# A change to a kernel

A Trainium2 kernel in raw Bass. Each change is traced through the code before it is run; then its result is given, and at the end why.

## The inputs

From the reference program:

~~~python
D_MODEL = 2048
BATCH = 1
SEQ = 256
DEPTH = 1
GRID_W = 64
CTX_LEN = 256
MIX_W = D_MODEL
GDN_W = MIX_W // 2
HYENA_W = MIX_W - GDN_W
GDN_HEADS = 8
GDN_HEAD_DIM = GDN_W // GDN_HEADS
GDN_CONV = 5
GDN_CHUNK = 64
HYENA_CONV = 3
HYENA_EMB = 33
HYENA_FILTER_W = 64
HYENA_DECAY_TARGET = 1e-2
HYENA_FAST_PCT = 0.3
HYENA_SLOW_PCT = 1.5
D_FF = ((8 * D_MODEL // 3 + 255) // 256) * 256
EPS = 1e-6
COL_K = 0
COL_V = COL_K + GDN_W
COL_Q = COL_V + GDN_W
COL_BETA = COL_Q + GDN_W
COL_Z = COL_BETA + 4 * GDN_HEADS
COL_HY = COL_Z + GDN_W
IN_COLS = COL_HY + 3 * HYENA_W
kernel_name = "hybrid_gdn_hyena_prefix_dit_block"
~~~

The reference program's inputs, by name, type and shape:

~~~text
x: float32 [1, 256, 2048]
c: float32 [1, 2048]
ctx: float32 [1, 256, 2048]
c_ctx: float32 [2048]
w_mod: float32 [1, 2048, 12288]
b_mod: float32 [1, 12288]
norm_pre_mix: float32 [1, 2048]
norm_post_mix: float32 [1, 2048]
norm_pre_ffn: float32 [1, 2048]
norm_post_ffn: float32 [1, 2048]
w_in: float32 [1, 2048, 7200]
conv_qkv: float32 [1, 5, 3072]
a_log: float32 [1, 2, 8]
dt_bias: float32 [1, 2, 8]
gdn_norm: float32 [1, 128]
conv_hy: float32 [1, 3, 3072]
conv_hy_b: float32 [1, 3072]
filt_w1: float32 [1, 33, 64]
filt_b1: float32 [1, 64]
filt_freq1: float32 [1, 64]
filt_w2: float32 [1, 64, 64]
filt_b2: float32 [1, 64]
filt_freq2: float32 [1, 64]
filt_w3: float32 [1, 64, 64]
filt_b3: float32 [1, 64]
filt_freq3: float32 [1, 64]
filt_w4: float32 [1, 64, 2048]
hyena_bias: float32 [1, 1024]
w_out: float32 [1, 2048, 2048]
w_gate: float32 [1, 2048, 5632]
w_up: float32 [1, 2048, 5632]
w_down: float32 [1, 5632, 2048]
~~~

## The kernel

This version passes the check below. Parts that the changes do not touch are left out, as marked.

~~~python
from contextlib import ExitStack
import numpy as np
import concourse.bass as bass
from concourse import mybir
F32 = mybir.dt.float32
F32R = mybir.dt.float32r
BF16 = mybir.dt.bfloat16
I32 = mybir.dt.int32
ALU = mybir.AluOpType
ACT = mybir.ActivationFunctionType
P = 128
D = 2048
KT_N = D // P
SEQ = 256
TOK = 512
CH = 128
NCHUNK = TOK // CH
HEADS = 8
# ... lines 19 to 31 left out
LEVELS = (1, 2, 4, 8, 16, 32, 64)
# ... lines 33 to 66 left out
    def at(self, t):
        p = next(p for p in reversed(list(self.phases.values())) if t >= p.base)
        return p, (t - p.base) // p.n, (t - p.base) % p.n
# ... lines 70 to 84 left out
        before = sum(1 for t in range(p.base) if self.raw[t] == s)
        return 16 * (before + p.raw.count(s) * i + p.raw[:j + 1].count(s))
def levels_mask():
    i, j = np.arange(CH)[:, None], np.arange(CH)[None, :]
    return np.stack([((i // (2 * s)) == (j // (2 * s))) & ((i // s) % 2 == 1) & ((j // s) % 2 == 0) for s in LEVELS])
def host_constants():
    f = np.float32
# ... lines 92 to 98 stand in the diff
    C, S = np.cos(t * w), np.sin(t * w)
    tile = lambda a: a.astype(f).reshape(2, P, SEQ).transpose(1, 0, 2)
    c["c_dft"] = np.stack([tile(C), tile(S), tile(C.T / SEQ), tile(-S.T / SEQ)], axis=1).copy()
    t32 = np.arange(SEQ, dtype=f)
    t01 = (t32 / f(SEQ - 1)).astype(f)
    bands = (EMB - 1) // 2
    freqs = np.linspace(1e-4, bands - 1, bands, dtype=f)
    ang = (f(2.0 * np.pi / SEQ) * t32[:, None] * freqs[None, :]).astype(f)
    z = np.concatenate([t01[:, None], np.cos(ang), -np.sin(ang)], axis=-1).astype(f)
    c["c_pos"] = z.T.copy()
    hi, lo = np.log(1e-2) / 0.3, np.log(1e-2) / 1.5
    deltas = np.abs(np.linspace(lo, hi, HY_CH, dtype=f))
    win = np.exp(-t01[:, None] * deltas[None, :]).astype(f)
    c["c_win"] = win.reshape(2, P, HY_CH).transpose(1, 0, 2).copy()
    return c
def build(nc, A, out):
    ctx = ExitStack()
    with ctx:
        base0 = (nc.sbuf_base + 63) // 64 * 64
        KB = 1024
        def at(name, kb, shape, dt=F32):
            return nc.alloc_sbuf_tensor_at(name, shape, dt, offset=base0 + int(kb * KB))
        def sem(name):
            return ctx.enter_context(nc.semaphore(name))
        hh = at("h_hi", 0, [P, KT_N, TOK], F32R)
        hl = at("h_lo", 32, [P, KT_N, TOK], F32R)
# ... lines 125 to 135 stand in the diff
        taps = at("taps", 129.125, [P, HEADS, 15])
# ... lines 137 to 143 stand in the diff
        hct = at("hy_taps", 131.625, [P, 12])
        scal = at("scales", 131.75, [P, 2, 2, KT_N])
        mixf = at("mix_f32", 132, [P, HEADS, SEQ])
        x0 = at("hy_x0", 140, [P, HEADS, SEQ])
        utok = at("u_tok", 148, [P, 2, HY_CH])
# ... lines 149 to 151 left out
        cx1 = at("hy_x1", 164.0625, [P, SEQ])
        cvh = at("hy_v", 165.0625, [P, SEQ])
        zs = at("z_silu", 166.0625, [P, SEQ])
        G0_ = 167.0625
        ktok = at("k_tok", G0_, [P, NCHUNK, P])
# ... lines 157 to 166 stand in the diff
        rows = at("mod_rows", 198, [2, TOK])
        mraw = at("w_mod_raw", 0, [P, 8, TILE])
        mpiece = at("w_mod_piece", 201.0625, [P, 2, 512])
        macc = at("w_mod_sum", 205.0625, [P, 512])
        macc_a = at("w_mod_sum_a", 132, [P, 4, 512])
        macc_c = at("w_mod_sum_c", 188, [P, 4, 512])
        mtile = [at(f"w_mod_tile{s}", kb, [P, TILE]) for s, kb in enumerate((168, 176, 184, 192))]
        mtile_b = [at(f"w_mod_tile_b{s}", 88 + 8 * s, [P, TILE]) for s in range(4)]
        mtile_c = [at(f"w_mod_tile_c{s}", 170 + 8 * s, [P, TILE]) for s in range(2)]
        mtile_d = [at(f"w_mod_tile_d{s}", kb, [P, TILE]) for s, kb in enumerate((196, 176))]
# ... lines 177 to 190 left out
        yb = at("y_buf", 164, [P, HEADS, SEQ])
# ... lines 192 to 207 left out
        G = [ctx.enter_context(nc.psum_tensor(f"g{i}", [P, 512], F32)) for i in range(6)]
# ... lines 209 to 217 left out
        src = {"gates": (A["w_gates_t"], 0),
               "head0": (A["w_heads_t"], 0), "heads": (A["w_heads_t"], 7), "out0": (A["w_out_t"], 0), "out": (A["w_out_t"], 2),
               "ffa0": (A["w_ff_t"], 0), "ffa": (A["w_ff_t"], 4), "ffb": (A["w_ff_t"], 24), "down": (A["w_down_t"], 0)}
        DNK = 11
        size = lambda p: DNK * P if p is DN else TILE
        landed = [sem(f"raw_landed{s}") for s in range(RAW_SLOTS)]
        hi_ready, lo_ready, w_used = sem("w_hi_ready"), sem("w_lo_ready"), sem("w_tile_used")
        c_in, consts_in, x_in, aux_in, res_in, stored = sem("c_in"), sem("consts_in"), sem("x_in"), sem("aux_in"), sem("res_in"), sem("stored")
        cs_ready, cs_act, xsq_done, xsum_done, xn_done = sem("c_ready"), sem("c_act"), sem("x_squared"), sem("x_summed"), sem("x_normed")
        xsq_used = sem("x_sq_used")
        mod_landed = [sem(f"mod_landed{s}") for s in range(8)]
        mod_used, rows_out, rows_t, mod_cols = sem("mod_tile_used"), sem("mod_rows_out"), sem("mod_rows_t"), sem("mod_cols")
        mtile_landed, mtile_done = [sem(f"mod_late_landed{s}") for s in range(4)], sem("mod_late_tile_done")
        piece_landed = [sem(f"mod_piece_landed{s}") for s in range(2)]
        piece_scaled, piece_done, macc_used = (sem("mod_piece_scaled"), sem("mod_piece_done"), sem("mod_sum_used"))
        scal_ready, hx_ready, h_hi, h_lo = sem("scales_ready"), sem("h_ctx_scaled"), sem("h_hi_ready"), sem("h_lo_ready")
# ... lines 234 to 250 stand in the diff
        PIECES = (1, 2, 3, 5, 6, 9, 10, 13, 14, 17, 18, 19, 21, 22, 23, 25)
        HOP_SLOT = (0, 3, 4, 6, 7, 8, 9, 10, 11, 12, 13, 14, 15, 16, 17, 18, 19, 19, 20, 20, 21, 21, 22, 22, 23, 23, 24, 27)
        VI, AI, CI = ({n: k for k, n in enumerate(x)} for x in (VS, AS, CS))
        def wait_conv(e, h, name):
            e.wait_ge(conv_st, h * len(CS) + (CI[name] + 1))
        def wait_dve(e, h, name):
            e.wait_ge(dve_st, h * len(VS) + (VI[name] + 1))
        def wait_act(e, h, name):
            e.wait_ge(act_st, h * len(AS) + (AI[name] + 1))
        def wait_hop(e, h, k):
            e.wait_ge(hop_done, h * HOPS + (k + 1))
        def bc(a, n=P):
            return a.unsqueeze(2).broadcast_to([a.shape[0], a.shape[1], n])
# ... lines 264 to 269 stand in the diff
            e.drain()
            for _ in range(3):
                e.tensor_tensor(t, y, y, ALU.mult)
                e.drain()
                e.scalar_tensor_tensor(out=t, in0=t, scalar=-0.5, in1=x, op0=ALU.mult, op1=ALU.mult)
# ... lines 275 to 278 left out
        def split_hi(e, p, i, j):
            e.wait_ge(landed[p.raw[j]], st.landed(p, i, j))
            e.copy(whi[p.split[j]][:, :size(p)], raw[p.raw[j]][:, :size(p)]).then_inc(hi_ready, 1)
# ... lines 282 to 294 left out
        def mm3(e, o, s, kk, xh, xl, first, last):
            a, b = whi[s][:, kk * P:(kk + 1) * P], wlo[s][:, kk * P:(kk + 1) * P]
# ... lines 297 to 300 left out
        def mod_column_sum(pe, done, n, sums, bank):
            pe.wait_ge(done, n)
# ... lines 303 to 306 left out
        def gdn_pe(pe, h, k):
            last = None
            both = ((0, "f"), (1, "b"))
            if k == 0:
                wait_conv(pe, h, "q")
                wait_dve(pe, h, "hv")
                for c in range(NCHUNK):
                    pe.transpose(G[0][:, c * P:(c + 1) * P], silu[0][:, c // 2, (c % 2) * P:(c % 2 + 1) * P], IDN)
                for c in range(NCHUNK):
                    pe.transpose(G[1][:, c * P:(c + 1) * P], silu[1][:, c // 2, (c % 2) * P:(c % 2 + 1) * P], IDN)
                for c in range(2):
                    pe.transpose(G[2][:, c * P:(c + 1) * P], silu[2][:, 0, c * P:(c + 1) * P], IDN)
                for d in range(2):
                    for c in range(NCHUNK):
                        last = pe.matmul(G[3 + d][:, c * P:(c + 1) * P], gst[:, d, c:c + 1].broadcast_to([P, P]),
                                         TRI[d], start=True, stop=True)
            elif k == 1:
                wait_dve(pe, h, "norm")
# ... lines 325 to 331 stand in the diff
                for c in range(NCHUNK):
                    pe.matmul(G[5][:, c * P:(c + 1) * P], kT[:, c], kT[:, c], start=True, stop=True)
# ... lines 334 to 359 stand in the diff
                    c = ORDER[d][n]
                    if what == 0:
# ... lines 362 to 383 stand in the diff
            else:
                last.then_inc(hop_done, 1)
        def head_piece(pe, p, i, h, slot):
            j, q = slot // 4, slot % 4
            n = TOK if j < 2 else SEQ
            if q == 0:
# ... lines 390 to 393 left out
                elif j == 1 and not first:
                    pe.wait_ge(evac, 8 * h)
                elif j >= 2:
# ... lines 397 to 409 left out
        def filter_pe(pe, slot):
# ... lines 411 to 437 left out
            elif slot == 25:
                pe.wait_ge(evac, 8 * HEADS)
                pe.wait_ge(hya, 11)
                transform_u(pe, 0)
        def gates_pe(pe, slot):
# ... lines 443 to 447 left out
            elif slot == 3:
# ... lines 449 to 451 left out
                pe.matmul(G[2][:, 0:64], ONES, gt[:, :, :], start=True, stop=True).then_inc(gates_t, 1)
# ... lines 453 to 471 left out
        def _(pe):
# ... lines 473 to 567 left out
            with pe.Fori(0, DN.iters) as i:
                for j in range(8):
# ... lines 570 to 573 left out
                    for kk in range(DNK):
                        k = (j % 4) * DNK + kk
                        lo = flo[0][:, k] if k < 12 else flo[1][:, k - 12]
                        last = mm3(pe, b[:, :SEQ], DN.split[j], kk, fhi[:, k], lo, k == 0, k == FF_T - 1)
# ... lines 578 to 581 left out
        def mod_piece(act, n, q, acc):
            act.wait_ge(piece_landed[q % 2], 128 * n + 16 * (q // 2 + 1))
            act.activation(acc if q == 0 else mpiece[:, q % 2], mpiece[:, q % 2], ACT.Copy,
                           scale=cvec[:, 2, 2 * q:2 * q + 1]).then_inc(piece_scaled, 1)
        def gdn_act(act, h, k):
            def done(ins, name):
                ins.then_inc(act_st, 1)
# ... lines 589 to 627 stand in the diff
                act.wait_ge(hyd, (slot + 1) // 2)
                act.activation(fm[:, 0], fm[:, 1], ACT.Sin).then_inc(hya, 1)
            elif 16 <= slot < 24:
                q = slot - 16
                part, ft, n = q // 4, (q // 2) % 2, q % 2
                act.wait_ge(hyp, 12 + q)
                act.copy(kri[:, part, ft, n * 512:(n + 1) * 512], O[q % 2][:, :]).then_inc(hya, 1)
        @block.scalar
        def _(act):
            act.dma_start(cvec[:, 0], A["c_t"]).then_inc(c_in, 16)
            act.dma_start(sq[:], A["c_sq"]).then_inc(c_in, 16)
            act.wait_ge(c_in, 32)
            act.activation(cvec[:, 1], cvec[:, 0], ACT.Tanh, scale=0.5).then_inc(cs_act, 1)
            for k in range(0, KT_N, 4):
                act.dma_start(xc[:, k:k + 4], A["xc_t"][:, k:k + 4]).then_inc(x_in, 16)
            act.dma_start(levf[:], A["c_lev"]).then_inc(consts_in, 16)
            act.dma_start(vec[:], A["norms_t"]).then_inc(consts_in, 16)
            act.dma_start(bmod[:], A["b_mod_t"]).then_inc(consts_in, 16)
            act.dma_start(taps[:], A["conv_qkv_t"]).then_inc(consts_in, 16)
            act.dma_start(hytaps[:, :, 0:9], A["conv_hy_t"]).then_inc(consts_in, 16)
            act.dma_start(hytaps[:, :, 9:12], A["conv_hy_b_t"]).then_inc(consts_in, 16)
            act.dma_start(small[32:48, 0:1], A["a_log_t"]).then_inc(consts_in, 16)
            act.dma_start(small[32:48, 1:2], A["dt_bias_t"]).then_inc(consts_in, 16)
            act.dma_start(small[:, 2:3], A["gdn_norm_t"]).then_inc(consts_in, 16)
            act.dma_start(small[:, 3:4], A["gdn_norm_t"]).then_inc(consts_in, 16)
            def rows_evac(m, u, i):
# ... lines 654 to 656 left out
                act.copy(rows[:], O[u][0:2, :]).then_inc(rows_out, 1)
            for u in range(2):
                rows_evac(u, u, 0)
            for k in range(KT_N):
# ... lines 661 to 664 left out
                act.activation(xsq[:, k % 2], xc[:, k], ACT.Square).then_inc(xsq_done, 1)
# ... lines 666 to 672 left out
            for k0 in range(0, KT_N, 4):
                for k in range(k0, k0 + 4):
                    act.activation(xc[:, k, 0:SEQ], xc[:, k, 0:SEQ], ACT.Identity, bias=modc[:, 0, k:k + 1],
                                   scale=scal[:, 0, 0, k:k + 1])
                act.drain()
                for k in range(k0, k0 + 4):
                    act.wait_ge(hx_ready, k + 1)
                    act.copy(hh[:, k], xc[:, k]).then_inc(h_hi, 1)
# ... lines 681 to 690 left out
            act.activation(gb[32:48, 1], gb[32:48, 1], ACT.Ln, bias=1.0).then_inc(gates_act, 1)
            def evac_tile(p, i, h, j):
# ... lines 693 to 697 left out
                elif j == 3 and not first:
                    wait_dve(act, h - 1, "zs")
                elif j and j != 3:
                    wait_conv(act, h, (None, "k", "v", None, "q", "x1", "xv")[j])
                if j < 2:
                    act.copy(pre[:, :, 2:2 + SEQ], o[:, :].rearrange("p (s n) -> p s n", s=2)).then_inc(evac, 1)
                elif j == 3:
                    act.copy(zbuf[:], o[:, :SEQ]).then_inc(evac, 1)
                else:
                    act.copy(pre[:, 0, 2:2 + SEQ], o[:, :SEQ]).then_inc(evac, 1)
            def conv_tanh(h, j):
                wait_conv(act, h, ("ck", "cv", "cq")[j])
                n = silu[j].shape[1]
                act.activation(pre[:, 0:n, 2:2 + SEQ], silu[j][:], ACT.Tanh, scale=0.5).then_inc(tanh_st, 1)
            def gates_act2():
                act.wait_ge(gates_dve, 4)
                act.activation(tabs[:, 4:6], tabs[:, 4:6], ACT.Exp)
                act.activation(tabs[:, 3], tabs[:, 2], ACT.Exp).then_inc(gates_act, 1)
            def head_act(p, i, h, g):
# ... lines 717 to 739 left out
                if g is not None:
                    wait_dve(act, g, "mix")
                if h is not None:
                    act.wait_ge(uh_t, h + 1)
                    act.copy(utok[:, :, bass.ds(h * P, P)], O[1][:, 0:SEQ].rearrange("p (t n) -> p t n", t=2)).then_inc(evac, 1)
# ... lines 745 to 749 left out
            act.copy(mh[:, 0:8], mixf[:]).then_inc(hya, 1)
            act.wait_ge(hyd, 24)
            act.copy(mh[:, 8:16], yb[:]).then_inc(hya, 1)
            act.sem_inc(wo_free, 2)
            def out_act(p, i, m0):
                for j in range(2):
# ... lines 756 to 760 left out
                    act.activation(osq[:, j], O[j][:, :SEQ], ACT.Square).then_inc(wo_sq, 1)
# ... lines 762 to 766 left out
            for k in range(KT_N):
# ... lines 768 to 772 left out
                act.activation(osq[:, k % 2], xres[:, k], ACT.Square).then_inc(s2_sq, 1)
            for k in range(KT_N):
                act.wait_ge(h2_f, k + 1)
                act.activation(h2h[:, k], h2f[:, k], ACT.Identity, bias=modc[:, 0, 48 + k:49 + k]).then_inc(h2_hi, 1)
            act.sem_inc(ff_act, 2)
            def ff_act_(p, i, m0):
                for u in range(2):
# ... lines 780 to 784 left out
                    act.copy(fhi[:, bass.ds(m, 1), :], fa[:, u:u + 1]).then_inc(ff_hi, 1)
# ... lines 786 to 791 left out
            def dn_act(i):
                for j in range(8):
                    refill(act, split_hi, DN, i, j)
                    if j % 4 == 3:
                        act.copy(dn[:, bass.ds(2 * i + j // 4, 1), :], O[j // 4][:, :SEQ].unsqueeze(1)).then_inc(dn_free, 1)
            with act.Fori(0, DN.iters - 1) as i:
                dn_act(i)
            dn_act(DN.iters - 1)
            act.drain()
            for k in range(KT_N):
# ... lines 802 to 809 stand in the diff
            view = lambda t: pre[..., t:t + w]
            if bias is None:
                last = e.tensor_scalar(dst, view(0), taps_of(0), None, mulv)
            else:
                last = e.tensor_scalar(dst, view(0), taps_of(0), bias, mulv, addv)
            for t in range(1, n):
                e.drain()
                last = e.scalar_tensor_tensor(out=dst, in0=view(t), scalar=taps_of(t), in1=dst, op0=mulv, op1=addv)
# ... lines 818 to 820 left out
        def mod_tile(v, t, raw_, count, acc):
            for kk in range(4):
                k = 4 * (t % 4) + kk
                c = cvec[:, 2, 2 * k:2 * k + 1]
                part = raw_[:, kk * 512:(kk + 1) * 512]
                if kk == 0:
# ... lines 827 to 829 left out
                else:
                    last = v.scalar_tensor_tensor(out=acc, in0=part, scalar=c, in1=acc, op0=mulv, op1=addv)
                if kk == 3:
                    last.then_inc(mtile_done, 1)
                v.drain()
        def modulation(v, n, chunks, count, bank):
# ... lines 836 to 844 stand in the diff
            both = ((0, "f"), (1, "b"))
            if k == -1:
                v.tensor_copy(hvv.rearrange("p t c d -> p (t c) d").unsqueeze(3),
                              tabs[:].rearrange("p t c (d h) -> p (t c) d h", d=2)[:, :, :, bass.ds(h, 1)])
                done(v.tensor_copy(gst[:].unsqueeze(3),
                                   gt[:].rearrange("p c (d h) -> p d c h", d=2)[:, :, :, bass.ds(h, 1)]))
                wait_act(v, h, "tz")
                done(v.scalar_tensor_tensor(out=zs[:], in0=zs[:], scalar=1.0, in1=zbuf[:], op0=addv, op1=mulv))
            elif k == 0:
                wait_act(v, h, "ss")
                v.tensor_scalar(ss[:, 1], ss[:, 0], 0.25, EPS, mulv, addv)
                v.drain()
                newton(v, ss[:, 2], ss[:, 1], ss[:, 3])
                v.tensor_scalar(ss[:, 1, 0:4], ss[:, 2, 0:4], 0.5, None, mulv)
# ... lines 859 to 924 stand in the diff
                for d, _ in both:
                    c = ORDER[d][n]
                    if n == 0:
                        done(v.tensor_copy(bS[d][:, 1], G[3 * d + 1][:, 0:P]))
                    else:
                        done(v.scalar_tensor_tensor(out=bS[d][:, (n + 1) % 2], in0=bS[d][:, n % 2],
                                                    scalar=hvv[:, E_LAST, c, d:d + 1], in1=G[3 * d + 1][:, 0:P],
# ... lines 932 to 954 stand in the diff
                                            in1=zs[:].unsqueeze(1), op0=mulv, op1=mulv))
        def filter_dve(v, slot):
            if slot in (1, 3, 5):
                l = (slot - 1) // 2
                v.wait_ge(hyp, l + 1)
                v.tensor_scalar(fm[:, 1], O[0][0:FW, 0:SEQ], fv[:, 2 * l:2 * l + 1], fv[:, 2 * l + 1:2 * l + 2], addv, mulv)
                v.drain()
                v.tensor_scalar(fm[:, 2], fm[:, 1], 1 / (2 * np.pi), 12582912.0, mulv, addv)
                v.drain()
                v.tensor_scalar(fm[:, 2], fm[:, 2], 12582912.0, None, subv)
                for c in TWO_PI:
                    v.drain()
                    v.scalar_tensor_tensor(out=fm[:, 1], in0=fm[:, 2], scalar=-c, in1=fm[:, 1], op0=mulv, op1=addv)
                v.drain()
                v.tensor_scalar(fm[:, 1], fm[:, 1], PI_IN, -PI_IN, ALU.min, ALU.max).then_inc(hyd, 1)
            elif 7 <= slot < 15:
# ... lines 971 to 975 left out
                if slot == 10:
                    v.tensor_tensor(filt[0:1, 0, 0:HY_CH], filt[0:1, 0, 0:HY_CH], hb0[:], addv)
                    v.memset(filt[0:1, 0, HY_CH:], 0.0)
                    v.drain()
            elif slot == 15:
# ... lines 981 to 986 left out
        def _(v):
# ... lines 988 to 994 left out
            def mod_columns(m):
                v.wait_ge(rows_t, m + 1)
                v.tensor_tensor(modc[:, :, bass.ds(4 * m, 4)], G[1][:, 0:8].rearrange("p (b q) -> p q b", q=2),
                                bmod[:, bass.ds(4 * m, 4)].unsqueeze(1).broadcast_to([P, 2, 4]), addv).then_inc(mod_cols, 1)
# ... lines 999 to 1020 left out
            for k in range(KT_N):
                v.tensor_scalar(xc[:, k, SEQ:TOK], xc[:, k, SEQ:TOK], scal[:, 1, 0, k:k + 1], modc[:, 1, k:k + 1],
                                mulv, addv).then_inc(hx_ready, 1)
            for k in range(KT_N):
                v.wait_ge(h_hi, k + 1)
                v.tensor_tensor(hl[:, k], xc[:, k], hh[:, k].bitcast(F32), subv).then_inc(h_lo, 1)
# ... lines 1027 to 1037 left out
            def short_conv(h, j):
# ... lines 1039 to 1048 left out
                bias = hct[:, 9 + b:10 + b]
                src_ = pre[:, 0, 1:3 + SEQ]
                if j == 6:
                    conv(v, x0[:, bass.ds(h, 1), :], src_.unsqueeze(1), tap, HW_, bias).then_inc(conv_st, 1)
                elif j == 4:
# ... lines 1054 to 1057 left out
                    conv(v, cx1[:], src_, tap, HW_, bias).then_inc(conv_st, 1)
                else:
                    conv(v, cvh[:], src_, tap, HW_, bias)
# ... lines 1061 to 1063 left out
            def conv_silu(h, j):
                v.wait_ge(tanh_st, 3 * h + (j + 1))
                n = silu[j].shape[1]
                v.scalar_tensor_tensor(out=silu[j][:], in0=pre[:, 0:n, 2:2 + SEQ], scalar=1.0, in1=silu[j][:],
                                       op0=addv, op1=mulv).then_inc(conv_st, 1)
            def gates_dve2(slot):
                if slot == 1:
                    v.wait_ge(gates_t, 1)
                    g0 = G[0][:, 0:256].rearrange("p (c n) -> p c n", c=NCHUNK)
                    v.tensor_copy(gt[:], g0[:, :, 32:48]).then_inc(gates_dve, 1)
                    v.tensor_copy(tabs[:, BETA], g0[:, :, 0:16])
                elif slot == 3:
                    v.wait_ge(gates_t, 2)
                    v.tensor_copy(tabs[:, GCUM].rearrange("p c (d h) -> p d c h", d=2),
                                  G[1][:, 0:64].rearrange("p (d c h) -> p d c h", d=2, c=NCHUNK))
                    v.drain()
                    gl = G[2][:, 0:64].rearrange("p (c n) -> p c n", c=NCHUNK)
                    v.tensor_tensor(tabs[:, E_REM], gl, tabs[:, GCUM], subv)
                    v.tensor_copy(tabs[:, E_LAST], gl).then_inc(gates_dve, 1)
                elif slot == 5:
                    v.wait_ge(gates_act, 2)
# ... lines 1085 to 1090 stand in the diff
                        gates_dve2(slot)
                    if g is not None:
                        if slot == 0:
                            gdn_dve(v, g, -1)
                        for k in range(HOPS):
# ... lines 1096 to 1123 left out
            for q in range(4):
# ... lines 1125 to 1134 left out
                v.tensor_tensor(pp[:, 1, ft, n * 512:(n + 1) * 512], hyt[:, 2], hyt[:, 3], subv).then_inc(hyd, 1)
                v.drain()
            v.wait_ge(hya, 12)
            v.tensor_tensor(ml[:, 0:8], mixf[:], mh[:, 0:8].bitcast(F32), subv).then_inc(mix_lo, 1)
# ... lines 1139 to 1143 left out
            v.tensor_tensor(ml[:, 8:16], yb[:], mh[:, 8:16].bitcast(F32), subv).then_inc(hyd, 1)
# ... lines 1145 to 1167 left out
            for k in range(KT_N):
                v.scalar_tensor_tensor(out=xres[:, k], in0=ot[:, k], scalar=scal2[:, 0, k:k + 1], in1=xres[:, k],
                                       op0=mulv, op1=addv).then_inc(post1, 1)
# ... lines 1171 to 1178 left out
            for k in range(KT_N):
                v.wait_ge(h2_hi, k + 1)
                v.scalar_tensor_tensor(out=h2l[:, k], in0=h2f[:, k], scalar=modc[:, 0, 48 + k:49 + k],
                                       in1=h2h[:, k].bitcast(F32), op0=addv, op1=subv).then_inc(h2_lo, 1)
            v.drain()
            def ff_dve(p, i, m0, lo, l0):
                for u in range(2):
# ... lines 1186 to 1191 left out
                    v.tensor_tensor(lo[:, bass.ds(m - l0, 1), :], fa[:, u:u + 1], fhi[:, bass.ds(m, 1), :].bitcast(F32),
                                    subv).then_inc(ff_lo, 1)
# ... lines 1194 to 1216 left out
            for k in range(KT_N):
                v.scalar_tensor_tensor(out=res[:, k], in0=dn[:, k], scalar=scal2[:, 2, k:k + 1], in1=xres[:, k],
                                       op0=mulv, op1=addv).then_inc(fin, 1)
        def mod_piece_load(g, n, q):
            g.dma_start(mpiece[:, q % 2], A["w_mod_t"][4 * n + 48 + q // 4][:, (q % 4) * 512:(q % 4 + 1) * 512]).then_inc(
# ... lines 1222 to 1235 left out
        def _(g):
            g.wait_ge(cs_ready, 1)
            g.wait_ge(rows_out, 1)
            for t in range(4):
                g.dma_start(mtile_b[t][:], A["w_mod_t"][32 + t]).then_inc(mtile_landed[t], 16)
            g.wait_ge(h_lo, KT_N)
            for t in range(4, 16):
                if t >= 8:
                    g.wait_ge(mtile_done, t - 3)
                g.dma_start(mtile[t % 4][:], A["w_mod_t"][32 + t]).then_inc(mtile_landed[t % 4], 16)
# ... lines 1246 to 1251 left out
            for t in range(16):
# ... lines 1253 to 1256 left out
                g.dma_start((mtile_c, mtile_d)[t // 12][t % 2][:], A["w_mod_t"][80 + t]).then_inc(mtile_landed[t % 2], 16)
        @block.sync
        def _(sp):
# ... lines 1260 to 1275 left out
            def mod_load(i, s, first):
                if not first:
                    sp.wait_ge(mod_used, 8 * i + s - 7)
                sp.dma_start(mraw[:, s], A["w_mod_t"][8 * i + s]).then_inc(mod_landed[s], 16)
# ... lines 1280 to 1288 left out
            sp.dma_start(dft[:], A["c_dft"]).then_inc(aux_in, 16)
            sp.dma_start(win[:], A["c_win"]).then_inc(aux_in, 16)
            wait_hop(sp, HEADS - 1, 0)
            wait_conv(sp, HEADS - 1, "x0")
            wait_dve(sp, HEADS - 1, "zs")
            sp.wait_ge(uh_t, HEADS)
            sp.dma_start(fw[0:EMB, 0:FW], A["filt_w1"]).then_inc(aux_in, 16)
            sp.dma_start(fw[:, FW:2 * FW], A["filt_w2"]).then_inc(aux_in, 16)
            sp.dma_start(fw[:, 2 * FW:3 * FW], A["filt_w3"]).then_inc(aux_in, 16)
            sp.dma_start(fw[:, 3 * FW:3 * FW + 2 * HY_CH], A["filt_w4"]).then_inc(aux_in, 16)
            sp.dma_start(fv[:], A["filt_v"]).then_inc(aux_in, 16)
            sp.dma_start(fm[0:EMB, 3], A["c_pos"]).then_inc(aux_in, 16)
            sp.dma_start(hb0[:], A["hyena_bias"]).then_inc(aux_in, 16)
            sp.wait_ge(hyd, 24)
            sp.dma_start(xres[:], A["xres_t"]).then_inc(res_in, 16)
# ... lines 1304 to 1310 left out
def layouts(inputs):
# ... lines 1312 to 1316 left out
    def blocks(w):
# ... lines 1318 to 1370 left out
~~~

## The check

Each version is built for the chip and then run in the instruction-level simulator with its race detector on. The run must end, and the outputs must be finite and agree with the reference within bounds. A version can fail by a data race, a semaphore race, a deadlock, NaN or inf, wrong values, a read of memory that it has not written, or a refusal by the build. The simulator fills memory that was never written with NaN and refuses most reads of bytes that still belong to an earlier tile.

## Change 1, to the kernel above

~~~diff
--- before.py
+++ after.py
@@ -92,7 +92,9 @@
     i, j = np.arange(P)[:, None], np.arange(P)[None, :]
     c = {}
     m = levels_mask()
-    c["c_lev"] = np.stack([m, m.transpose(0, 2, 1)]).transpose(2, 0, 1, 3).astype(f).copy()
+    pairs = m | m.transpose(0, 2, 1)
+    blocks = np.stack([np.where((i // s) % 2 == 0, i >= j, i <= j) for s in LEVELS[1:]])
+    c["c_lev"] = np.concatenate([pairs, blocks]).transpose(1, 0, 2).astype(f).copy()
     c["c_sq"] = np.stack([i == j, i <= j, i >= j, np.ones((P, P), bool)]).transpose(1, 0, 2).astype(f).copy()
     t = np.arange(SEQ, dtype=np.float64)[:, None]
     w = 2 * np.pi * (np.arange(SEQ, dtype=np.float64)[None, :] + 0.5) / (2 * SEQ)
@@ -125,11 +127,11 @@
         raw = [at(f"w_raw{s}", 64 + 8 * s, [P, TILE]) for s in range(RAW_SLOTS)]
         whi = [at(f"w_hi{s}", 88 + 8 * s, [P, TILE], F32R) for s in range(SPLIT_SLOTS)]
         wlo = [at(f"w_lo{s}", 104 + 8 * s, [P, TILE], F32R) for s in range(SPLIT_SLOTS)]
-        lev = at("lev", 120, [P, 2, 7, P], BF16)
-        levf = at("lev_f32", 140, [P, 2, 7, P])
+        lev = at("lev", 120, [P, 13, P], BF16)
+        levf = at("lev_f32", 140, [P, 13, P])
         sq = at("squares", 124, [P, 4, P])
-        tabs = at("tabs", 126, [P, 6, NCHUNK, 2 * HEADS])
-        gt = at("g_tok", 127.5, [P, NCHUNK, 2 * HEADS])
+        tabs = at("tabs", 126, [P, 7, NCHUNK, 2 * HEADS])
+        gt = at("g_tok", 123.25, [P, NCHUNK, 2 * HEADS])
         vec = at("vectors", 127.75, [P, 4, KT_N])
         modc = at("mod", 128, [P, 2, 96])
         bmod = at("bmod", 128.75, [P, 96])
@@ -137,7 +139,7 @@
         hytaps = at("hytaps", 129.625, [P, HEADS, 12])
         small = at("small", 130, [P, 64])
         cvec = at("c_vec", 130.5, [P, 3, 2 * KT_N])
-        hv = at("head_vectors", 131, [P, 6 * NCHUNK * 2])
+        hv = at("head_vectors", 131, [P, 7 * NCHUNK * 2])
         gst = at("g_static", 131.25, [P, 2, NCHUNK])
         ss = at("sumsq", 131.375, [P, 4, 6])
         ct = at("head_taps", 131.5, [P, 15])
@@ -157,10 +159,12 @@
         vtok = at("v_tok", G0_ + 2, [P, NCHUNK, P])
         kT = at("k_T", G0_ + 4, [P, NCHUNK, P])
         qT = at("q_T", G0_ + 6, [P, 2, P])
-        bA, bB, bX, bT, bZ = ([at(f"{n}{d}", G0_ + 7 + 2 * q + 14 * d, [P, NCHUNK, P]) for d in range(2)]
-                              for q, n in enumerate("ABXTZ"))
-        att, qe, bS = ([at(f"{n}{d}", G0_ + 17 + q + 14 * d, [P, 2, P]) for d in range(2)]
-                       for q, n in enumerate(("attn", "qe", "S")))
+        bA, bM, bY, bUT, bU, bDT, bD, bBeta = (at(n, G0_ + 7 + 2 * q, [P, NCHUNK, P])
+                                               for q, n in enumerate(("A", "M", "YT", "UT", "U", "DT", "D", "beta_rows")))
+        att, qe, bS, vt = ([at(f"{n}{d}", G0_ + 23 + 2 * q + d, [P, 2, P]) for d in range(2)]
+                           for q, n in enumerate(("attn", "qe", "S", "v_new")))
+        bZ, bK = (bDT, bM), (bA, bU)
+        qn, oraw = bUT, bD
         xc = at("xc", 156, [P, KT_N, TOK])
         xsq = at("x_sq", 188, [P, 2, TOK])
         rr = at("rms", 192, [P, 3, TOK])
@@ -234,17 +238,18 @@
         gates_act, gates_dve, gates_t = sem("gates_act"), sem("gates_dve"), sem("gates_pe")
         evac, conv_st, tanh_st, uh_t = sem("head_tile_out"), sem("conv_stage"), sem("conv_tanh"), sem("uh_transposed")
         hop_done, act_st, dve_st = sem("gdn_pe_hop"), sem("gdn_act_stage"), sem("gdn_dve_stage")
+        nt_done = sem("gdn_transposed_correction")
         hyp, hya, hyd, mix_lo = sem("hyena_pe"), sem("hyena_act"), sem("hyena_dve"), sem("mix_lo_ready")
         wo_free, wo_sq, wo_sum, post1 = sem("out_bank_free"), sem("out_sq"), sem("out_sq_used"), sem("res_done")
         s2_sq, s2_sum, h2_f, h2_hi, h2_lo = sem("res_sq"), sem("res_sq_used"), sem("h2_f32"), sem("h2_hi"), sem("h2_lo")
         ff_silu, ff_act, ff_hi, ff_lo = sem("ff_silu"), sem("ff_act"), sem("ff_hi"), sem("ff_lo")
         dn_free, dn_sq, dn_sum, fin = sem("down_bank_free"), sem("down_sq"), sem("down_sq_used"), sem("result_ready")
-        VS = ["hv", "zs", "norm", "bv", "dmax", "A", "B0f", "B0b", "z1", "B1f", "B1b", "attn"] + [
-            x for l in range(1, 7) for x in ([f"B{l + 1}f", f"B{l + 1}b"] if l < 6 else ["ks"]) + [f"L{l}f", f"L{l}b"]] + [
+        VS = ["hv", "zs", "norm", "bv", "dmax", "A", "M0", "DT1", "D1", "attn"] + [
+            x for l in range(1, 6) for x in (f"DT{l + 1}", f"D{l + 1}")] + ["ks", "Zf", "Zb"] + [
                   f"{w}{n}{d}" for n in range(4) for w, ds_ in (("vt", "fb"), ("s", "fb")) for d in ds_ if not (w == "s" and n == 3)
-              ] + ["osum", "o", "mix"]
-        AS = ["tz", "ss", "kt", "exp"] + [f"X{l}{d}" for l in range(1, 7) for d in "fb"] + [
-            f"vn{n}{d}" for n in range(4) for d in "fb"] + ["of", "os"]
+              ] + ["o", "mix"]
+        AS = ["tz", "beta", "ss", "kt", "exp"] + [f"Y{l}" for l in range(1, 7)] + [
+            f"vn{n}{d}" for n in range(4) for d in "fb"] + ["os"]
         CS = ["ck", "k", "cv", "v", "cq", "q", "x1", "xv", "x0"]
         HOPS = 28
         EARLY = (0, 1, 2, 4, 5, 6, 9, 10, 13, 17, 18, 21)
@@ -264,6 +269,8 @@
         def mid(a, m=NCHUNK):
             return a.unsqueeze(1).broadcast_to([a.shape[0], m, a.shape[1]])
         IDN, TRI, ONES = sq[:, 0], (sq[:, 1], sq[:, 2]), sq[:, 3]
+        hvv = hv[:].rearrange("p (t c d) -> p t c d", t=7, c=NCHUNK)
+        BETA, HALF_BETA, GCUM, NEG_BETA_EG, E_REM, E_LAST, BETA_GAP = range(7)
         flat = lambda t: t[:].rearrange("p a b -> p (a b)")
         def newton(e, y, x, t):
             e.tensor_scalar(y.bitcast(I32), x.bitcast(I32), -0.5, float(0x5F3759DF), ALU.mult, ALU.add)
@@ -325,7 +332,7 @@
                 for c in range(NCHUNK):
                     pe.transpose(G[0][:, c * P:(c + 1) * P], ktok[:, c], IDN)
                 for c in range(2):
-                    last = pe.transpose(G[2][:, c * P:(c + 1) * P], bX[1][:, c], IDN)
+                    last = pe.transpose(G[2][:, c * P:(c + 1) * P], qn[:, c], IDN)
             elif k == 2:
                 wait_act(pe, h, "kt")
                 wait_dve(pe, h, "bv")
@@ -334,26 +341,24 @@
                 for c in range(2):
                     last = pe.matmul(G[1][:, c * P:(c + 1) * P], kT[:, c], qT[:, c], start=True, stop=True)
             elif k == 3:
-                wait_dve(pe, h, "B0b")
-                for d, _ in both:
-                    for c in range(NCHUNK):
-                        last = pe.matmul(G[3 * d][:, c * P:(c + 1) * P], bB[d][:, c], IDN, start=True, stop=True)
+                wait_dve(pe, h, "M0")
+                for c in range(NCHUNK):
+                    last = pe.transpose(G[2][:, c * P:(c + 1) * P], bM[:, c], IDN)
             elif k < 16:
                 lv, second = 1 + (k - 4) // 2, (k - 4) % 2
-                for d, n in both:
-                    if not second:
-                        wait_dve(pe, h, f"B{lv}{n}")
-                        wait_dve(pe, h, f"L{lv - 1}{n}" if lv > 1 else "z1")
+                if not second:
+                    wait_dve(pe, h, f"DT{lv}")
+                    for c in range(NCHUNK):
+                        last = pe.matmul(G[0][:, c * P:(c + 1) * P], bM[:, c], bDT[:, c], start=True, stop=True)
+                else:
+                    wait_dve(pe, h, f"D{lv}")
+                    wait_act(pe, h, f"Y{lv}")
+                    for c in range(NCHUNK):
+                        last = pe.matmul(G[2][:, c * P:(c + 1) * P], bD[:, c], bY[:, c], start=True, stop=True)
+                    if lv < 6:
+                        last.then_inc(nt_done, 1)
                         for c in range(NCHUNK):
-                            last = pe.matmul(G[3 * d][:, c * P:(c + 1) * P], bB[d][:, c], bZ[d][:, c], start=True, stop=True)
-                    else:
-                        if lv == 1 and d == 0:
-                            wait_dve(pe, h, "attn")
-                        wait_act(pe, h, f"X{lv}{n}")
-                        for c in range(NCHUNK):
-                            last = pe.matmul(G[3 * d + 1][:, c * P:(c + 1) * P], bT[d][:, c], bX[d][:, c], start=True, stop=True)
-                        for c in range(NCHUNK if lv < 6 else 0):
-                            last = pe.matmul(G[3 * d + 2][:, c * P:(c + 1) * P], bX[d][:, c], bT[d][:, c], start=True, stop=True)
+                            last = pe.matmul(G[4][:, c * P:(c + 1) * P], bY[:, c], bD[:, c], start=True, stop=True)
             elif k < 27:
                 n, what = (0, k - 15) if k < 18 else (1 + (k - 18) // 3, (k - 18) % 3)
                 for d, m in both:
@@ -362,22 +367,26 @@
                         wait_dve(pe, h, f"s{n - 1}{m}")
                         last = pe.matmul(G[3 * d][:, P:2 * P], kT[:, c], bS[d][:, n % 2], start=True, stop=True)
                     elif what == 1:
-                        wait_dve(pe, h, f"vt{n}{m}")
-                        last = pe.matmul(G[3 * d][:, 0:P], bZ[d][:, c], bB[d][:, 0], start=True, stop=True)
+                        wait_dve(pe, h, f"Z{m}" if n == 0 else f"vt{n}{m}")
+                        if n == 0:
+                            wait_dve(pe, h, f"vt0{m}")
+                        last = pe.matmul(G[3 * d][:, 0:P], bZ[d][:, c], vt[d][:, 0], start=True, stop=True)
                     else:
                         wait_act(pe, h, f"vn{n}{m}")
                         if c < 2:
-                            oo = G[3 * d + 2][:, c * P:(c + 1) * P]
-                            pe.matmul(oo, qe[d][:, c], bS[d][:, n % 2], start=True, stop=False)
-                            last = pe.matmul(oo, att[d][:, c], bB[d][:, 1], start=False, stop=True)
+                            if n == 2:
+                                wait_dve(pe, h, "attn")
+                            oo = G[(2, 5)[c]][:, 0:P]
+                            pe.matmul(oo, qe[d][:, c], bS[d][:, n % 2], start=(n == 2), stop=False)
+                            last = pe.matmul(oo, att[d][:, c], vt[d][:, 1], start=False, stop=(n == 3))
                         if n < 3:
                             if n == 0:
                                 wait_dve(pe, h, "ks")
-                            last = pe.matmul(G[3 * d + 1][:, 0:P], bA[d][:, c], bB[d][:, 1], start=True, stop=True)
+                            last = pe.matmul(G[3 * d + 1][:, 0:P], bK[d][:, c], vt[d][:, 1], start=True, stop=True)
             else:
                 wait_dve(pe, h, "o")
                 for c in range(2):
-                    last = pe.transpose(G[1][:, c * P:(c + 1) * P], bX[0][:, c], IDN)
+                    last = pe.transpose(G[1][:, c * P:(c + 1) * P], oraw[:, c], IDN)
             if k == 27:
                 mod_column_sum(pe, piece_done, 15 * h + 15, [macc], G[1])
                 pe.drain().then_inc(hop_done, 1)
@@ -589,39 +598,41 @@
             if k == -1:
                 act.wait_ge(evac, 8 * h + 4)
                 done(act.activation(zs[:], zbuf[:], ACT.Tanh, scale=0.5), "tz")
+                wait_dve(act, h, "hv")
+                for c in range(NCHUNK):
+                    last = act.activation(bBeta[:, c], TRI[1], ACT.Identity, scale=hvv[:, BETA_GAP, c, 0:1],
+                                          bias=hvv[:, BETA, c, 1:2])
+                done(last, "beta")
             elif k == 0:
                 wait_hop(act, h, 0)
                 for c in range(NCHUNK):
-                    act.activation(bX[0][:, c], G[0][:, c * P:(c + 1) * P], ACT.Square, accum_out=ss[:, 0, c:c + 1])
+                    act.activation(bY[:, c], G[0][:, c * P:(c + 1) * P], ACT.Square, accum_out=ss[:, 0, c:c + 1])
                 for c in range(2):
-                    last = act.activation(bZ[1][:, c], G[2][:, c * P:(c + 1) * P], ACT.Square, accum_out=ss[:, 0, 4 + c:5 + c])
+                    last = act.activation(bU[:, c], G[2][:, c * P:(c + 1) * P], ACT.Square, accum_out=ss[:, 0, 4 + c:5 + c])
                 done(last, "ss")
             elif k == 1:
                 wait_hop(act, h, 1)
                 act.copy(kT[:], G[0][:, :].rearrange("p (c n) -> p c n", c=NCHUNK))
                 done(act.copy(qT[:], G[2][:, 0:SEQ].rearrange("p (c n) -> p c n", c=2)), "kt")
                 wait_dve(act, h, "dmax")
+                act.activation(bA[:], bA[:], ACT.Exp, scale=-1.0)
+                act.activation(att[0][:], att[0][:], ACT.Exp)
                 for d in range(2):
-                    act.activation(bA[d][:], bA[d][:], ACT.Exp, scale=-1.0)
-                    act.activation(att[d][:], att[d][:], ACT.Exp)
                     last = act.activation(qe[d][:], G[3 + d][:, 0:SEQ].rearrange("p (c n) -> p c n", c=2), ACT.Exp)
                 done(last, "exp")
             elif 4 <= k < 16 and k % 2 == 0:
                 wait_hop(act, h, k)
                 lv = 1 + (k - 4) // 2
-                for d, m in ((0, "f"), (1, "b")):
-                    done(act.copy(bX[d][:], G[3 * d][:, :].rearrange("p (c n) -> p c n", c=NCHUNK)), f"X{lv}{m}")
+                done(act.copy(bY[:], G[0][:, :].rearrange("p (c n) -> p c n", c=NCHUNK)), f"Y{lv}")
             elif k == 16 or k in (19, 22, 25):
                 wait_hop(act, h, k)
                 n = 0 if k == 16 else (k - 16) // 3
                 for d, m in ((0, "f"), (1, "b")):
-                    done(act.copy(bB[d][:, 1], G[3 * d][:, 0:P]), f"vn{n}{m}")
+                    done(act.copy(vt[d][:, 1], G[3 * d][:, 0:P]), f"vn{n}{m}")
             elif k == 26:
                 wait_hop(act, h, 26)
-                done(act.copy(bX[0][:, 0:2], G[2][:, 0:SEQ].rearrange("p (c n) -> p c n", c=2)), "of")
-                wait_dve(act, h, "osum")
                 for c in range(2):
-                    last = act.activation(bX[1][:, c], bX[0][:, c], ACT.Square, accum_out=ss[:, 3, c:c + 1])
+                    last = act.activation(bY[:, c], G[(2, 5)[c]][:, 0:P], ACT.Square, accum_out=ss[:, 3, c:c + 1])
                 done(last, "os")
         def filter_act(act, slot):
             if slot in (1, 3, 5):
@@ -802,8 +813,6 @@
                 if k >= 2:
                     act.wait_ge(dn_sum, k - 1)
                 act.activation(osq2[:, k % 2], dn[:, k], ACT.Square).then_inc(dn_sq, 1)
-        hvv = hv[:].rearrange("p (t c d) -> p t c d", t=6, c=NCHUNK)
-        BETA, HALF_BETA, GCUM, NEG_BETA_EG, E_REM, E_LAST = range(6)
         mulv, addv, subv = ALU.mult, ALU.add, ALU.subtract
         def conv(e, dst, pre, taps_of, n, bias=None):
             w = dst.shape[-1]
@@ -836,9 +845,10 @@
             v.wait_ge(macc_used, count)
             w = 4 * chunks
             v.tensor_tensor(modc[:, 0, bass.ds(4 * n + 32, w)], bank[:, SEQ:SEQ + w], bmod[:, bass.ds(4 * n + 32, w)], addv)
-        def level_blocks(v, lv):
-            for d in range(2):
-                v.tensor_tensor(bB[d][:], bA[d][:], mid(lev[:, d, lv]), mulv).then_inc(dve_st, 1)
+        def pair_blocks(v, lv):
+            return v.tensor_tensor(bM[:], bA[:], mid(lev[:, lv]), mulv)
+        def half_blocks(v, dst, src, lv):
+            return v.tensor_tensor(dst[:], src[:], mid(lev[:, 6 + lv]), mulv)
         def gdn_dve(v, h, k):
             def done(ins):
                 ins.then_inc(dve_st, 1)
@@ -859,66 +869,65 @@
                 v.tensor_scalar(ss[:, 1, 4:6], ss[:, 2, 4:6], 0.5 * HD ** -0.5, None, mulv)
                 v.drain()
                 v.tensor_tensor(ktok[:], G[0][:, :].rearrange("p (c n) -> p c n", c=NCHUNK), bc(ss[:, 1, 0:4]), mulv)
-                done(v.tensor_tensor(bX[1][:, 0:2], G[2][:, 0:SEQ].rearrange("p (c n) -> p c n", c=2), bc(ss[:, 1, 4:6]), mulv))
+                done(v.tensor_tensor(qn[:, 0:2], G[2][:, 0:SEQ].rearrange("p (c n) -> p c n", c=2), bc(ss[:, 1, 4:6]), mulv))
                 done(v.tensor_copy(vtok[:], G[1][:, :].rearrange("p (c n) -> p c n", c=NCHUNK)))
+                for d, t in ((0, bA), (1, bDT)):
+                    v.tensor_tensor(t[:], G[3 + d][:, :].rearrange("p (c n) -> p c n", c=NCHUNK), bc(hvv[:, GCUM, :, d]), subv)
+                v.drain()
+                v.tensor_tensor(att[0][:], bA[:, 0:2], bDT[:, 0:2], ALU.min)
+                v.drain()
+                done(v.tensor_tensor(bA[:], bA[:], bDT[:], ALU.max))
+            elif k == 2:
+                wait_act(v, h, "exp")
+                v.tensor_tensor(bA[:], bA[:], bBeta[:], mulv)
+                v.drain()
+                wait_hop(v, h, 2)
+                done(v.tensor_tensor(bA[:], bA[:], G[5][:, :].rearrange("p (c n) -> p c n", c=NCHUNK), mulv))
+                v.drain()
+                done(pair_blocks(v, 0))
+                v.drain()
+                v.tensor_tensor(bU[:], mid(IDN), bM[:], subv)
+                v.drain()
+            elif k == 3:
+                wait_hop(v, h, 3)
+                v.tensor_tensor(bUT[:], mid(IDN), G[2][:, :].rearrange("p (c n) -> p c n", c=NCHUNK), subv)
+                pair_blocks(v, 1)
+                v.drain()
+                done(half_blocks(v, bDT, bUT, 1))
+                done(half_blocks(v, bD, bU, 1))
+                v.tensor_tensor(att[0][:], att[0][:], G[1][:, 0:SEQ].rearrange("p (c n) -> p c n", c=2), mulv)
                 for d in range(2):
-                    v.tensor_tensor(bA[d][:], G[3 + d][:, :].rearrange("p (c n) -> p c n", c=NCHUNK), bc(hvv[:, GCUM, :, d]), subv)
-                v.drain()
-                for d in range(2):
-                    v.tensor_scalar(att[d][:], bA[d][:, 0:2], 0.0, None, ALU.min)
-                v.drain()
-                for d in range(2):
-                    last = v.tensor_scalar(bA[d][:], bA[d][:], 0.0, None, ALU.max)
-                done(last)
-            elif k == 2:
-                wait_hop(v, h, 2)
-                wait_act(v, h, "exp")
-                kk = G[5][:, :].rearrange("p (c n) -> p c n", c=NCHUNK)
-                for d in range(2):
-                    v.tensor_tensor(bA[d][:], bA[d][:], kk, mulv)
-                v.drain()
-                for d in range(2):
-                    last = v.tensor_tensor(bA[d][:], bA[d][:], bc(hvv[:, BETA, :, d]), mulv)
-                done(last)
-                v.drain()
-                level_blocks(v, 0)
-            elif k == 3:
-                v.drain()
-                for d in range(2):
-                    v.tensor_tensor(bT[d][:], mid(IDN), bB[d][:], subv)
-                wait_hop(v, h, 3)
-                for d in range(2):
-                    last = v.tensor_tensor(bZ[d][:], mid(IDN), G[3 * d][:, :].rearrange("p (c n) -> p c n", c=NCHUNK), subv)
-                done(last)
-                v.drain()
-                level_blocks(v, 1)
-                for d in range(2):
-                    v.tensor_tensor(att[d][:], att[d][:], G[1][:, 0:SEQ].rearrange("p (c n) -> p c n", c=2), mulv)
                     v.tensor_tensor(qe[d][:], qe[d][:], qT[:], mulv)
                 v.drain()
-                for d in range(2):
-                    last = v.tensor_tensor(att[d][:], att[d][:], mid(TRI[d], 2), mulv)
-                done(last)
+                v.tensor_tensor(att[1][:], att[0][:], mid(TRI[1], 2), mulv)
+                v.drain()
+                done(v.tensor_tensor(att[0][:], att[0][:], mid(TRI[0], 2), mulv))
             elif 4 < k < 16 and k % 2:
                 lv = 1 + (k - 4) // 2
                 if lv < 6:
                     wait_hop(v, h, k - 1)
-                    level_blocks(v, lv + 1)
+                    pair_blocks(v, lv + 1)
+                    v.wait_ge(nt_done, 5 * h + lv)
                 else:
                     v.drain()
                     for d in range(2):
-                        last = v.tensor_tensor(bA[d][:], ktok[:], bc(hvv[:, E_REM, :, d]), mulv)
+                        last = v.tensor_tensor(bK[d][:], ktok[:], bc(hvv[:, E_REM, :, d]), mulv)
                     done(last)
-                wait_hop(v, h, k)
-                for d, _ in both:
-                    last = v.tensor_tensor(bZ[d][:], bZ[d][:], G[3 * d + 1][:, :].rearrange("p (c n) -> p c n", c=NCHUNK), subv)
-                    if lv < 6:
-                        last = v.tensor_tensor(bT[d][:], bT[d][:], G[3 * d + 2][:, :].rearrange("p (c n) -> p c n", c=NCHUNK), subv)
-                    done(last)
-                if lv == 6:
+                    wait_hop(v, h, k)
+                v.tensor_tensor(bUT[:], bUT[:], G[2][:, :].rearrange("p (c n) -> p c n", c=NCHUNK), subv)
+                v.drain()
+                if lv < 6:
+                    done(half_blocks(v, bDT, bUT, lv + 1))
+                    wait_hop(v, h, k)
+                    v.tensor_tensor(bU[:], bU[:], G[4][:, :].rearrange("p (c n) -> p c n", c=NCHUNK), subv)
+                    v.drain()
+                    done(half_blocks(v, bD, bU, lv + 1))
+                else:
+                    for d in range(2):
+                        done(v.tensor_tensor(bZ[d][:], bUT[:], mid(TRI[d]), mulv))
                     for d, _ in both:
                         c = ORDER[d][0]
-                        done(v.tensor_scalar(bB[d][:, 0], vtok[:, c], hvv[:, HALF_BETA, c, d:d + 1], None, mulv))
+                        done(v.tensor_scalar(vt[d][:, 0], vtok[:, c], hvv[:, HALF_BETA, c, d:d + 1], None, mulv))
             elif k in (17, 20, 23):
                 n = (k - 17) // 3
                 wait_hop(v, h, k)
@@ -932,23 +941,23 @@
                                                     op0=mulv, op1=addv))
                 for d, _ in both:
                     c = ORDER[d][n + 1]
-                    v.tensor_scalar(bB[d][:, 0], vtok[:, c], hvv[:, HALF_BETA, c, d:d + 1], None, mulv)
+                    v.tensor_scalar(vt[d][:, 0], vtok[:, c], hvv[:, HALF_BETA, c, d:d + 1], None, mulv)
                 v.drain()
             elif k in (18, 21, 24):
                 n = 1 + (k - 18) // 3
                 wait_hop(v, h, k)
                 for d, _ in both:
                     c = ORDER[d][n]
-                    done(v.scalar_tensor_tensor(out=bB[d][:, 0], in0=G[3 * d][:, P:2 * P], scalar=hvv[:, NEG_BETA_EG, c, d:d + 1],
-                                                in1=bB[d][:, 0], op0=mulv, op1=addv))
+                    done(v.scalar_tensor_tensor(out=vt[d][:, 0], in0=G[3 * d][:, P:2 * P], scalar=hvv[:, NEG_BETA_EG, c, d:d + 1],
+                                                in1=vt[d][:, 0], op0=mulv, op1=addv))
             elif k == 26:
-                wait_act(v, h, "of")
-                done(v.tensor_tensor(bX[0][:, 0:2], bX[0][:, 0:2], G[5][:, 0:SEQ].rearrange("p (c n) -> p c n", c=2), addv))
                 wait_act(v, h, "os")
                 v.tensor_scalar(ss[:, 1, 0:2], ss[:, 3, 0:2], 1.0 / HD, EPS, mulv, addv)
                 v.drain()
                 newton(v, ss[:, 2, 0:2], ss[:, 1, 0:2], ss[:, 0, 0:2])
-                done(v.tensor_tensor(bX[0][:, 0:2], bX[0][:, 0:2], bc(ss[:, 2, 0:2]), mulv))
+                for c in range(2):
+                    last = v.tensor_scalar(oraw[:, c], G[(2, 5)[c]][:, 0:P], ss[:, 2, c:c + 1], None, mulv)
+                done(last)
             elif k == 27:
                 wait_hop(v, h, 27)
                 done(v.scalar_tensor_tensor(out=mixf[:, bass.ds(h, 1), :], in0=G[1][:, 0:SEQ].unsqueeze(1), scalar=small[:, 3:4],
@@ -1085,6 +1094,8 @@
                     v.scalar_tensor_tensor(out=tabs[:, NEG_BETA_EG], in0=tabs[:, NEG_BETA_EG], scalar=-1.0, in1=tabs[:, BETA],
                                            op0=mulv, op1=mulv)
                     v.tensor_scalar(tabs[:, HALF_BETA], tabs[:, BETA], 0.5, None, mulv)
+                    v.tensor_tensor(tabs[:, BETA_GAP, :, 0:HEADS], tabs[:, BETA, :, 0:HEADS], tabs[:, BETA, :, HEADS:], subv)
+                    v.memset(tabs[:, BETA_GAP, :, HEADS:], 0.0)
             def head_dve(p, i, h, g):
                 for slot in range(28):
                     if p is H0:
~~~

### Trace

**1. Hunks in order.**
- Host: `c_lev` becomes 13 masks, 7 `pairs` and 6 `blocks`.
- SBUF constants: `lev`, `levf`, `tabs`, `hv` are resized and `gt` moves to 123.25 KB.
- SBUF GDN buffers: per-direction A/B/X/T/Z become shared `bA, bM, bY, bUT, bU, bDT, bD, bBeta`; `vt` is new; `bZ`, `bK`, `qn`, `oraw` are aliases.
- Semaphores: `nt_done` is new, and `VS`/`AS` are rewritten.
- `hvv` and its indices move up, with t=7.
- PE: levels use G0, G2, G4. Outputs accumulate in G2 (c=0) and G5 (c=1).
- ACT: `beta` stage, single `Y{l}`, squares read straight from PSUM.
- DVE: half blocks, `U`/`UT` updates, `Z` masking, output scaling.
- Gates: `BETA_GAP` rows.

**2. Space.** `lev` is 13·128·2 = 3328 B, ending at 123.25 KB. `gt` takes 256 B to 123.5, and `sq` starts at 124. `tabs` is 7·64·4 = 1792 B, ending at 127.75 where `vec` starts. `hv` is 224 B, below `gst` at +256 B. The eight 2 KB buffers run from G0_+7 to +23. The eight 1 KB ones end at +31 = 198.0625 KB, below the old end 201.0625. `bD` covers a former 1 KB gap (187.0625 to 188.0625). The printed buffers there (`xc`, `mtile`) belong to the earlier phase; lines 177 to 190 are left out. No printed overlap is live.

**3. Stage counts.** DVE gives hv, zs at k=-1; norm, bv, dmax at 0; A, M0 at 2; DT1, D1, attn at 3. Then k=5..13 gives DT2, D2 … DT6, D6. k=15 gives ks, Zf, Zb, vt0f, vt0b; then s0 at 17, vt1 at 18, up to vt3 at 24, and o, mix. This matches `VS` name by name. ACT gives tz, beta, ss, kt, exp, Y1..Y6, eight vn, os. This matches `AS`.

**4. Is `beta` a deadlock or an unwritten read?** ACT now does `wait_dve(act, h, "hv")` after `tz`. DVE at k=-1 performs the `hvv` and `gst` copies before its `wait_act(v, h, "tz")`, so neither blocks the other there. ACT's call site is left out. However, `tz` overwrites `zs`, which the previous head's "mix" reads, and its only printed wait is on `evac`. A race-free call therefore follows `wait_dve(act, g, "mix")`, when DVE is ready to start the next k=-1. `TRI[1]` was loaded under `c_in`, and ACT waited for 32. `BETA_GAP` columns 0:8 are computed and 8:16 memset before `hv` copies all 28 rows. The next overwrite of `hv` follows DVE's "exp" wait, which is after `beta` on ACT.

**5. Does one matrix hold both directions?** G3 minus GCUM is cum_f[n]−cum_f[p], nonnegative for n<p. The backward difference is nonnegative for n>p. `max` thus picks forward below the diagonal and backward above it; `min` picks the opposite halves, which are the halves that `att` keeps. `bBeta` is gap·(p≥n)+beta_b, giving beta_f below and beta_b above. `att[1]` is formed before `att[0]` is masked in place, with a drain between. The values match the old per-direction ones.

**6. Is the doubling algebra right?** Mask 6+lv corresponds to s=2^lv. On U it keeps lower in even blocks and upper in odd ones, the right factor R. On UT it gives the transpose of the left factor L (upper in even blocks, lower in odd). G0 = M^T·L^T = (LM)^T = Y. G2 = R^T·Y = (LMR)^T is subtracted from UT, and G4 = Y^T·R = LMR from U. Lower-left becomes T22·A21·T11 forward, and upper-right T11·A12·T22 backward. Level 0, `IDN − bM`, starts both. Final `bUT*TRI[d]` is T^T per direction, as the lhsT of step 16 needs.

**7. Level hazards, lv=1.** PE k=3 transposes `bM` into G2; the qT reader of G2 finished under "kt". DVE waits hop 3 before overwriting `bM` with pair 1, and DT1 comes after a drain, so DT1 covers `bM`. PE k=4 writes G0, last read under "kt". PE k=5 waits D1 and Y1, writes G2 (read before DT1), increments `nt_done`, then writes G4 (its exp reader is ordered before D1).

**8. Middle trip, lv=3 (k=8, 9).** DVE waits hop 8 before writing `bM`, so PE has finished reading it. It waits `nt_done` 5h+3 before reading G2 and writing `bDT`; the matmuls reading `bDT` came earlier, and the Trainium skill says matmuls complete in program order. Meanwhile PE's level products write only G4, another bank. DVE waits hop 9 before reading G4 and writing `bD`. ACT writes the next `bY` only after hop 10, which needs hop 9's reads complete. All five increments per head match 5h+lv.

**9. Last trip, lv=6.** There is no `nt_done`, and DVE waits hop 15. `bK` overwrites `bA` and `bU` before that wait, after a drain; PE reads neither in the levels. `bZ` overwrites `bDT` and `bM` after hop 15, when PE has finished with both.

**10. Is G1 safe without the old attn wait at level 1?** G1 holds kq, which DVE reads before "attn". PE's next write to G1 is at k=17, after "Z" at k=16, and Z is later than attn in DVE order. This closes.

**11. Output accumulation.** `start=(n == 2)` needs each c<2 bank to be first met at n=2 and again at n=3. `ORDER` is left out; context chunks first and reversed output order gives c=0 then 1 forward, 1 then 0 backward, which fits. Then G2 is started by forward at n=2 and completed by backward at n=3, and G5 the reverse. Would another matmul clear those bits? The Trainium skill confines a first-flag clear to one bank and the written quadrants. Between them PE's GDN hops write, apart from G2 and G5 themselves, G0, G1, G3 and G4 only. G2's last DVE read precedes Z, and G5's is A itself.

**12. Removed waits "of" and "osum".** ACT squares G2 and G5 after hop 26; DVE reads both after "os". The two engines are ordered on both banks. `oraw` is `bD`, last read at hop 15. PE k=27 waits "o", which also protects G5 for the next head's k=2. `tensor_scalar` has one PSUM input and a [P,1] SBUF scalar, a legal form.

**13. Scratch writes.** ACT k=0 writes `bY` and `bU` after hop 0, when the previous head's PE readers are complete. DVE rebuilds `bU` only after "exp". `qn` in `bUT` is read at hop 1 and overwritten after hop 3. `vt[:,1]` is rewritten by ACT only after the next hop of PE that follows its reads.

**14. Weighing.** No printed line shows a fault. The riskiest new access is `bDT` and `bUT` being updated before the full hop; `v.wait_ge(nt_done, 5 * h + lv)` closes it, since PE's level products then touch only G4, `bY` and `bD`. What remains uncertain is the unseen `ORDER`, the ACT call site and the hidden address list. The forecast is a pass.

Verdict before the run: it passes the check (chance of passing: 86 in 100).

### Result

The version passed the check. It also gave the right result on a Trainium2 chip.

## Why change 1 passed

A near version failed with a data race:

~~~text
PsumBankConflict: PSUM bank conflict (core 0): PE WRITE(g1) and the earlier DVE READ(g1) both use PSUM bank 1, partitions 0-31, and nothing orders them: the earlier instruction is DVE instruction #232 and engine PE is only synchronized with DVE instructions through #231.
Prior Instruction I-5373 : DVE TensorTensor out=[dt.float32@attn0_99_set:[[256, 128], [1, 256]]] in=[dt.float32@attn0_99_set:[[256, 128], [1, 256]], dt.float32@g1_set:[[512, 128], [1, 256]]] op=AluOpType.mult 
[cut]
~~~

From that version to this one:

~~~diff
--- before.py
+++ after.py
@@ -359,5 +359,5 @@
                         last.then_inc(nt_done, 1)
                         for c in range(NCHUNK):
-                            last = pe.matmul(G[1][:, c * P:(c + 1) * P], bY[:, c], bD[:, c], start=True, stop=True)
+                            last = pe.matmul(G[4][:, c * P:(c + 1) * P], bY[:, c], bD[:, c], start=True, stop=True)
             elif k < 27:
                 n, what = (0, k - 15) if k < 18 else (1 + (k - 18) // 3, (k - 18) % 3)
@@ -920,5 +920,5 @@
                     done(half_blocks(v, bDT, bUT, lv + 1))
                     wait_hop(v, h, k)
-                    v.tensor_tensor(bU[:], bU[:], G[1][:, :].rearrange("p (c n) -> p c n", c=NCHUNK), subv)
+                    v.tensor_tensor(bU[:], bU[:], G[4][:, :].rearrange("p (c n) -> p c n", c=NCHUNK), subv)
                     v.drain()
                     done(half_blocks(v, bD, bU, lv + 1))
~~~

The most fragile place is the third product of a doubling level, `bY` times `bD`, at level 1. PE enters k == 5 behind `wait_dve(pe, h, f"D{lv}")` and `Y1` only; the old `wait_dve(pe, h, "attn")` at that spot is gone. Bank G1 still holds the k·q product. DVE reads it in `v.tensor_tensor(att[0][:], att[0][:], G[1][:, 0:SEQ]`, issued right after `done(half_blocks(v, bD, bU, 1))`.

The near version sent this product to `G[1]`. Its message names the DVE read of g1 into `attn0` as #232 and says PE is synchronized only through #231. #231 is likely the `D1` instruction, and the PE write likely the level 1 matmul, since the message does not print it.

Here the target is `G[4][:, c * P:(c + 1) * P]`. G4's earlier readers are the DVE subtraction into `bDT` and the ACT `Exp` into `qe`. DVE runs `wait_act(v, h, "exp")` before `D1`, so the `D1` wait covers both. G1 is next written by the GDN hops at k == 17, behind `Z`, which follows `attn`.

The rule is the message's, and the Trainium skill's PSUM page agrees: two engines must not share a bank and quadrant at once. The near version on a chip: not run.

The trace in hindsight. The forecast was right. Step 7 decided it, with "then writes G4 (its exp reader is ordered before D1)"; it leaves out the DVE reader of G4 at k == 0, which also precedes D1. Step 10 asked about G1 and the removed `attn` wait, the near version's very fault, and closed it correctly.



Step 2's list of buffers over the former gap is incomplete: `xsq` and `macc_c`, both at 188, cover its last 64 bytes. Step 4's call site and step 11's `ORDER` rested on left-out lines. The pass shows that this build and these runs met no fault there; it does not print those lines.

To carry over. When a merge removes a cross-engine wait, list each PSUM bank that the consumer writes next, and check that every earlier read of it by the engine still waited for is issued at or before the stage still waited for, not one instruction after it, and that any read of it by another engine was waited for before that stage, as `exp` is before `D1` here.
